# A change to a kernel

A Trainium2 kernel in raw Bass. Each change is traced through the code before it is run; then its result is given, and at the end why.

## The inputs

From the reference program:

~~~python
D_MODEL = 1024
BATCH = 1
SEQ = 256
DEPTH = 2
N_MIXERS = 2
N_A = (DEPTH + 1) // 2
N_B = DEPTH // 2
EPS = 1e-6
A_HEADS = 4
A_DQK = D_MODEL // 8
A_DV = D_MODEL // 4
A_CHUNK = 64
A_TOK = 2 * A_HEADS * A_DQK + 2 * A_HEADS * A_DV + 2 * A_HEADS
B_HEADS = 16
B_KV_HEADS = 2
B_GROUP = B_HEADS // B_KV_HEADS
B_HD = D_MODEL // 16
B_WINDOW = 128
B_BLOCK = 128
B_TOK = (B_HEADS + 2 * B_KV_HEADS) * B_HD
ROT_DIM = B_HD // 4
ROPE_THETA = 500000.0
N_MEM = 256
M_HEADS = 4
M_HD = D_MODEL // 8
M_Q = M_HEADS * M_HD
A_IN = A_TOK + M_Q
B_IN = B_TOK + M_Q
A_OUT = A_HEADS * A_DV + M_Q
B_OUT = B_HEADS * B_HD + M_Q
D_FF = 256 * ((8 * D_MODEL // 3 + 255) // 256)
DEPTH_2 = 1
CHUNK = 64
SSD_EXPAND = 2
SSD_INNER = SSD_EXPAND * D_MODEL
SSD_HEAD_DIM = 64
SSD_HEADS = SSD_INNER // SSD_HEAD_DIM
SSD_GROUPS = 4
SSD_HPG = SSD_HEADS // SSD_GROUPS
SSD_STATE = 128
SSD_CONV = 4
SSD_XBC = SSD_INNER + 2 * SSD_GROUPS * SSD_STATE
SCONV_DIM = D_MODEL
SCONV_K = 3
def setup_inputs(seed=0):
    out = dict(first_inputs(seed))
    for name, value in second_inputs(seed + 1).items():
        if name != "x":
            out[name + "_2"] = value
    return out
def setup_inputs(seed=0):
    import zlib
    import numpy as np
    out = dict(_drawn_inputs(seed))
    spreads = {}
    factors = {'mem_norm_g': 8.0,
     'ffn2_norm_g': 2.892,
     'xa_q_norm_g': 8.0,
     'xa_k_norm_g': 8.0,
     'a_h_norm_g': 3.782,
     'b_q_norm_g': 8.0,
     'b_k_norm_g': 8.0,
     'b_sinks': 200.0,
     'ssd_conv_b_2': 30.692,
     'norm_mix_w_2': 3.495,
     'd_skip_2': 57.0,
     'ssd_norm_w_2': 41.845,
     'norm_ffn_w_2': 5.353}
    for name, (base, spread) in spreads.items():
        noise = np.random.default_rng([zlib.crc32(name.encode()), seed]).standard_normal(out[name].shape)
        drawn = base * np.exp(spread * noise) if base else spread * noise
        out[name] = __import__('jax').numpy.asarray(drawn.astype(out[name].dtype))
    for name, factor in factors.items():
        out[name] = (out[name] * factor).astype(out[name].dtype)
    return out
~~~

## The kernel

This version passes the check below. Parts that the changes do not touch are left out, as marked.

~~~python
from contextlib import ExitStack
import concourse.bass as bass
import numpy as np
from concourse import mybir
F32 = mybir.dt.float32
F32R = mybir.dt.float32r
I32 = mybir.dt.int32
U16 = mybir.dt.uint16
ALU = mybir.AluOpType
ACT = mybir.ActivationFunctionType
AXX = mybir.AxisListType.X
P = 128
T = 256
D = 1024
DT = D // P
FF = 2816
NI = FF // 256
RING = 3
UNIT = 2048
EPS = 1e-6
NEG = -1e30
A_HD, M_HD, B_HD = 128, 128, 64
A_TOK, A_GATES = 3080, 3072
B_TOK = 1280
# ... lines 25 to 30 stand in the diff
    def __call__(self, step):
        self.n += 1
        assert step not in self.found, step
        self.found[step] = self.n
        return 1
    def at(self, step):
        return self.known[step] if self.known else 1
def plan_units():
    first, opens = {}, []
# ... lines 40 to 46 stand in the diff
    add("mixa_out", "d" * (A_OUT // 256))
    add("ffn1", ffn)
    add("ffn2", ffn)
    add("mixb", "d" * 7)
# ... lines 51 to 65 left out
def build(nc, a, out, known=None):
    U, OPENS = plan_units()
# ... lines 68 to 70 left out
    vec, act_, pe_, pool_, root_ = (counts[e] for e in ("vec", "act", "pe", "pool", "root"))
    with ExitStack() as ctx:
        def sb(name, shape, dt=F32):
            return ctx.enter_context(nc.sbuf_tensor(name, shape, dt))
        def sem(name):
            return ctx.enter_context(nc.semaphore(name))
        w_raw = sb("w_raw", [P, RING, UNIT])
        w_hi = sb("w_hi", [P, RING, UNIT], F32R)
        w_lo = sb("w_lo", [P, RING, UNIT], F32R)
# ... lines 80 to 89 stand in the diff
        ident = sb("ident", [P, P])
        ones = sb("ones", [P, P])
        cols = sb("cols", [P, 3, P])
        mask = sb("mask", [P, 384])
# ... lines 94 to 98 left out
        gain_qk = sb("gain_qk", [P, 2])
        rope = band[:, 384:416].rearrange("p (k t) -> p k t", k=2)
        turn_q, turn_k = (band[:, 416 + 64 * k:480 + 64 * k].rearrange("p (k t d) -> p k t d", k=2, t=2) for k in range(2))
        gain_bq, gain_bk = band[:, 544:608], band[:, 608:672]
# ... lines 103 to 113 stand in the diff
        pos = KB(39, 1).bitcast(I32)[:, 0:2]
        sq_out = tiles(KB(0, 8), D)
        gate_s, h_s = tiles(KB(8, 2)), tiles(KB(10, 2))
# ... lines 117 to 129 left out
        w_split = sem("w_split")
        w_used = sem("w_used")
# ... lines 132 to 137 left out
        a_stored, nm_landed = (sem(n) for n in ("a_stored", "nm_landed"))
        rows_stored = sem("rows_stored")
        rows_landed = [sem(f"rows_landed{k}") for k in range(2)]
        acc_ready = sem("acc_ready")
        turned = sem("turned")
        fin_loaded = sem("fin_loaded")
        x_new = sem("x_new")
        xh_ready, xl_ready = sem("xh_ready"), sem("xl_ready")
# ... lines 146 to 151 stand in the diff
            v = w.rearrange("(k p) c -> p k c", p=P)[:, :, bass.ds(c, 256)]
# ... lines 153 to 162 left out
        def gu_src(f, half, i):
            gate, up, at, _ = FFNS[f]
            rows_ = slice(512 * half, 512 * half + 512)
            return tuple(w[rows_, :].rearrange("(k p) c -> p k c", p=P)[:, :, bass.ds(i * 256 + o, 256)] for w, o in ((gate, 0), (up, at)))
        def down_src(f, i):
            return d_src(FFNS[f][3], i * 256)
# ... lines 169 to 197 left out
        PHASES = [("mem", "mem", None), ("ffn0", "ffn0", None), ("mixa", "mix0", 0.5), ("ffn1", "ffn1", 1.0),
# ... lines 199 to 203 left out
        norm_of = {p[0]: (n, p[1], p[2]) for n, p in enumerate(PHASES)}
# ... lines 205 to 207 left out
        def quarters(n):
# ... lines 209 to 221 stand in the diff
            return ps[:, turn_bank(n, k), (k % 2) * T:(k % 2) * T + T]
        def normed_of(n):
            return (xg_hi, xg_lo) if n else (y_hi, y_lo)
        nth = {int(p[0][3:]): k for k, p in enumerate(q for q in PHASES if q[0].startswith("ffn"))}
        a_q, a_k = tiles(KB(0, 4)), tiles(KB(4, 4))
        a_nm, a_v = tiles(KB(8, 4)), tiles(KB(16, 8), D)
        a_e, a_s = tiles(KB(24, 6), 384), tiles(KB(30, 6), 384)
# ... lines 229 to 239 stand in the diff
        p_a, pt_a = tiles(KB(0, 8)), tiles(KB(8, 8))
# ... lines 241 to 274 left out
        s_gate = {("ga", tt): KB(16 + 4 * tt, 4) for tt in range(2)}
        s_gate.update({("gb", tt): g.rearrange("p a b -> p (a b)") for tt, g in enumerate((s_in, s_cv))})
        s_br = tiles(KB(32, 4), 512)
# ... lines 278 to 293 stand in the diff
        BANK.update({step: GB[i % 3] for i, step in enumerate(TURNS)})
        def query_r(b):
            return b_r[:, :, 4 * b:4 * b + 4]
        def half(b, h):
# ... lines 298 to 311 left out
        GATED_AT = {12: (0,), 14: (1,), 15: (2,), 17: (3,), 20: (4, 5), 21: (6, 7)}
# ... lines 313 to 320 stand in the diff
        a_spread = nc.dram_tensor("mixer_rows", (4, T), F32).ap()
        block = ctx.enter_context(nc.Block())
        def mem_quarter(eng, q):
            c = slice(256 * q, 256 * q + 256)
            eng.dma_start(memin[:, :, c], a["mem"][0].rearrange("(k p) d -> p k d", p=P)[:, :, c]).then_inc(mem_loaded[q], 16)
        def key_piece(eng, j):
            dst = w_raw[:, j // 4, 512 * (j % 4):512 * (j % 4) + 512]
            eng.dma_start(dst, a["mem_w_kv"][P * j:P * j + P, 0:512]).then_inc(piece_landed[j // 4, j % 4], 16)
        @block.sync
        def _(sp):
            def load(u, src, i=0, split_cols=False):
                if isinstance(i, int) and u + 6 * i >= NU:
                    return
                if u >= RING:
                    sp.wait_ge(w_split, u - RING + 1 + 6 * i)
                raw = w_raw[:, u % RING, :]
                width = UNIT // len(src)
                for j, part in enumerate(src):
                    if split_cols:
                        dst = raw.rearrange("p (k c) -> p k c", k=4)[:, :, 256 * j:256 * j + 256]
                    else:
                        dst = raw[:, width * j:width * j + width].rearrange("p (k c) -> p k c", k=part.shape[1])
                    sp.dma_start(dst, part).then_inc(piece_landed[u, j] if u < 2 else w_landed[u % RING], 16)
            def load_gates(u, w):
                sp.wait_ge(w_split, u - RING + 1)
                raw = w_raw[:, u % RING, :].rearrange("p (k c) -> p k c", c=256)
                v = w.rearrange("(k p) c -> p k c", p=P)
                sp.dma_start(raw[:, :, 0:32], v[:, :, A_GATES:A_GATES + 32]).then_inc(w_landed[u % RING], 16)
                sp.dma_start(raw[:, :, 32:256], v[:, :, A_GATES + 4:A_GATES + 228]).then_inc(w_landed[u % RING], 16)
# ... lines 350 to 356 stand in the diff
                gate_up(0, 0)
                gate_up(1, 0)
# ... lines 359 to 371 stand in the diff
                sp.wait_ge(pool_done, pool_.at("rows 0"))
                for at, ap, n, tile in vec_rows[2:]:
                    w = ap.shape[1]
                    for c in range(0, P, w):
                        sp.dma_start(rows[at:at + n, tile, c:c + w], ap).then_inc(loaded, 16)
                for j in range(2):
                    sp.dma_start(gate_bias[:, j:j + 1], a["a_gate_b"][0][4 * j:4 * j + 4].unsqueeze(1)).then_inc(loaded, 16)
# ... lines 379 to 396 left out
            def mixa():
# ... lines 398 to 413 left out
            def mixb():
# ... lines 415 to 422 left out
            def ssd():
# ... lines 424 to 472 left out
        def _(pool):
# ... lines 474 to 491 left out
            def mixb():
# ... lines 493 to 496 left out
            def mixa():
# ... lines 498 to 508 left out
            def ssd():
# ... lines 510 to 522 left out
            def ffn(f):
                base = (NI - 1) * nth[f]
                def cut(i):
                    for tt in range(2):
                        pool.wait_ge(ffn_h, 2 * (NI * nth[f] + i) + tt + 1)
                        pool.tensor_copy(h_words[:, :, tt::2], h_s[:, tt].bitcast(U16).rearrange("p (b c w) -> p w b c", w=2, c=P)).then_inc(ffn_cut, 1)
                def join(i):
# ... lines 530 to 541 stand in the diff
                elif name in ("mixa", "mixb", "ssd"):
                    {"mixa": mixa, "mixb": mixb, "ssd": ssd}[name]()
        @block.scalar
        def _(act):
            roots = [0]
            def round_(u, i=0):
                if isinstance(i, int) and u + 6 * i >= NU:
                    return
                act.wait_ge(w_landed[u % RING], 32 * (u // RING + (u % RING == 2)) + 64 * i)
                if u >= RING:
                    act.wait_ge(w_used, u - RING + 1 + 6 * i)
                act.activation(w_hi[:, u % RING, :], w_raw[:, u % RING, :], ACT.Copy).then_inc(w_rounded, 1)
# ... lines 554 to 601 left out
            def ffn(f, n, gain):
# ... lines 603 to 605 left out
                else:
# ... lines 607 to 614 left out
                    for j in range(2):
                        act.wait_ge(pe_done, pe_.at("M kT"))
                        act.activation(mem_k[:, 2 * j:2 * j + 2], tiles(ps[:, j, :]), ACT.Copy).then_inc(act_done, act_(f"M kT {j}"))
                if f:
# ... lines 619 to 654 stand in the diff
                def columns(k):
                    act.wait_ge(pe_done, pe_.at(f"M turn {k // 2}"))
                    act.activation(y_hi[:, k], block_of(n, k), ACT.Identity, scale=col(gain, k)).then_inc(xh_ready, 1)
                for j, ks in enumerate(KEY_ORDER):
# ... lines 659 to 666 left out
                for tt in range(2):
                    act.wait_ge(rs_vec, root_.at(f"norm {n}") + 3)
                    act.wait_ge(w_used, u + 2)
                    act.activation(key_rows[:, 512 * tt:512 * tt + 512], ps[:, 4 + tt, :], ACT.Identity,
                                   scale=mem_r[:, tt:tt + 1]).then_inc(act_done, act_(f"M k {tt}"))
# ... lines 672 to 694 left out
            def mixa(n, gain):
# ... lines 696 to 1022 left out
        def _(dve):
            roots = [0]
            def split(u, i=0):
                if isinstance(i, int) and u + 6 * i >= NU:
                    return
                s = u % RING
                dve.wait_ge(w_rounded, u + 1 + 6 * i)
                dve.tensor_tensor(w_lo[:, s, :], w_raw[:, s, :], w_hi[:, s, :].bitcast(F32),
                                  ALU.subtract).then_inc(w_split, 1)
# ... lines 1032 to 1107 left out
            def evac(dst, u, i=0, scale=1.0, r=None, at=None):
                dve.wait_ge(w_used, u + 1 + 6 * i)
                dve.scalar_tensor_tensor(out=dst, in0=tiles(ps[:, bank(u) if at is None else at, :]), scalar=scale, in1=wide(rstd[:, :] if r is None else r),
                                         op0=ALU.mult, op1=ALU.mult).then_inc(drained[u % RING], 1)
            def ffn(f, n, gain, factor):
                u = U[f"ffn{f}"]
                if f:
                    norm(n, gain, factor, u)
# ... lines 1116 to 1163 stand in the diff
                    dve.wait_ge(xh_ready, k + 1)
                    dve.scalar_tensor_tensor(out=y_lo[:, k], in0=block_of(n, k), scalar=col(gain, k), in1=y_hi[:, k].bitcast(F32),
                                             op0=ALU.mult, op1=ALU.subtract).then_inc(xl_ready, 1)
                for j, ks in enumerate(KEY_ORDER):
# ... lines 1168 to 1199 left out
            def rope_angles():
# ... lines 1201 to 1206 left out
                for j, shift in ((1, 0.0), (0, 0.25)):
# ... lines 1208 to 1217 left out
                    src = ang
# ... lines 1219 to 1413 left out
                        dve.tensor_tensor(b_s[:, h % 8], ps[:, BANK["S", h], 0:384], window[:, :], ALU.add).then_inc(vec_done, vec(f"B s {h}"))
# ... lines 1415 to 1635 left out
                            dve.scalar_tensor_tensor(out=s_merged[:, tt, 512 * g:512 * g + 512], in0=s_gate["ga", tt][:, 512 * g:512 * g + 512], scalar=1.0,
                                                     in1=ps[:, A_BANK[g][tt], :], op0=ALU.add, op1=ALU.mult).then_inc(vec_done, vec(f"S am {g} {tt}"))
# ... lines 1638 to 1770 left out
        def _(pe):
            def block_passes(dst, wsl, w_at, xh, xl, start, stop, inc=None):
                s = wsl
                hi, lo = w_hi[:, s, w_at:w_at + P], w_lo[:, s, w_at:w_at + P]
# ... lines 1775 to 1778 left out
            def row_passes(dst, xh, xl, s, at, start, stop, width=512, tile=None):
                hi, lo = w_hi[:, s, at:at + width], w_lo[:, s, at:at + width]
                if tile is not None:
                    pe.wait_ge(xh_ready, tile + 1)
                pe.matmul(dst, xh, hi, start=start, stop=False, skip_group_check=True)
                pe.matmul(dst, xh, lo, start=False, stop=False, skip_group_check=True)
                if tile is not None:
# ... lines 1786 to 1792 stand in the diff
                    pe.wait_ge(drained[s], fills[u] - 1 + 2 * i)
                order = [(n, off, k) for n, off in enumerate(offs) for k in range(8)]
                if norm is not None:
# ... lines 1796 to 1810 left out
            def norm_pair(u, norm):
# ... lines 1812 to 1823 left out
                for h in range(2):
                    ks = range(4 * h, 4 * h + 4)
# ... lines 1826 to 1863 left out
            def gate_up(u, half_, it=0, norm=None, first=None):
                s = u % RING
                pe.wait_ge(w_split, u + 1 + 6 * it)
                for tt in range(2):
                    if first is not None:
                        pe.wait_ge(ffn_h, first + tt)
                    for k in range(4):
                        kt = 4 * half_ + k
                        tok = slice(tt * P, tt * P + P)
                        last = row_passes(ps[:, 4 + tt, :], xg_hi[:, kt, tok], xg_lo[:, kt, tok], s, 512 * k, kt == 0, kt == 7,
                                          tile=8 * norm + kt if norm is not None and tt == 0 else None)
                    if half_ and tt == 0:
                        last.then_inc(ffn_gu, 1)
                    if norm is not None and norm > 1 and half_ == 0 and tt == 0:
                        turn(norm, 2)
                        turn(norm, 3)
                last.then_inc(w_used, 1)
# ... lines 1881 to 1890 left out
            def d_unit(u, it=0, Y=None, y0=0, start=False, norm=None, hidden=None):
                s = u % RING
                yh, yl = Y or (y_hi, y_lo)
                pe.wait_ge(w_split, u + 1 + 6 * it)
                for j, (tt, h) in enumerate(quarters(norm or 0)):
                    tok = slice(tt * P, tt * P + P)
                    if j == 3 and norm == len(PHASES) - 1:
                        pe.wait_ge(vec_done, vec.at("F partial"))
                        for c, dst in ((0, quarter(tt, h)[:, 0:256]), (256, ps[:, STAT, 0:256])):
                            for k in range(2):
                                last = row_passes(dst, yh[:, y0 + k, tok], yl[:, y0 + k, tok], s, k * D + 512 * h + c,
                                                  c == 256 and k == 0, k == 1, width=256)
                            if c == 0:
                                last.then_inc(acc_ready, 1)
                        continue
                    for k in range(2):
                        last = row_passes(quarter(tt, h), yh[:, y0 + k, tok], yl[:, y0 + k, tok], s, k * D + 512 * h,
                                          start and k == 0, k == 1)
                    if norm is not None and j < 3:
                        last.then_inc(acc_ready, 1)
                    if norm is not None and norm < len(PHASES) - 1 and j in (1, 2):
                        turn(norm, j - 1)
                    if hidden and j == 1:
                        hidden()
                last.then_inc(w_used, 1)
# ... lines 1916 to 1928 left out
            def ffn(f, n):
# ... lines 1930 to 1942 left out
                def hidden(i):
                    pe.wait_ge(ffn_h, 2 * (NI * nth[f] + i) + 2)
                    for fb in range(2):
# ... lines 1946 to 1974 stand in the diff
                    if j:
                        row_unit(u + 3, (6, 7), (y_hi, y_lo), 4, False, True)
                    else:
                        for k in range(4):
                            if k < 2:
                                pe.wait_ge(vec_done, vec.at(f"split half {u + 2}"))
# ... lines 1981 to 2385 left out
    half = B_HD // 8
# ... lines 2387 to 2401 left out
~~~

## The check

Each version is built for the chip and then run in the instruction-level simulator with its race detector on. The run must end, and the outputs must be finite and agree with the reference within bounds. A version can fail by a data race, a semaphore race, a deadlock, NaN or inf, wrong values, a read of memory that it has not written, or a refusal by the build. The simulator fills memory that was never written with NaN and refuses most reads of bytes that still belong to an earlier tile.

## Change 1, to the kernel above

~~~diff
--- before.py
+++ after.py
@@ -25,6 +25,15 @@
 A_OUT = 1536
 SSD_XBC, SSD_DT, SSD_SB, SSD_SC, SSD_SX, SSD_GA, SSD_GB = 2048, 5120, 5152, 6176, 7200, 8224, 9248
 SETS = {"lnexp": "natural_log_exp_and_others", "silu": "silu_and_others", "exp": "exp_and_others"}
+PAIR = 7
+def gate_at(i, half):
+    if i < PAIR + 2:
+        return half if i == 0 else 3 * PAIR + 1 if i == PAIR + 1 else 3 * i - 1 + half
+    return 3 * i - (3 if i == PAIR + 2 else 2) + half
+def down_at(i):
+    if i == NI - 1:
+        return 3 * NI - 2
+    return 3 * i + (4 if i < PAIR - 1 else 5 if i < PAIR + 1 else 3)
 class Count:
     def __init__(self, known):
         self.n, self.known, self.found = 0, known, {}
@@ -40,7 +49,7 @@
     def add(name, pattern):
         first[name] = len(opens)
         opens.extend(c == "g" for c in pattern)
-    ffn = "d" * (3 * NI)
+    ffn = "d" * (3 * NI - 1)
     add("mem", "dddd")
     add("ffn0", ffn)
     add("mixa", "ggggg" + "d" * 10)
@@ -80,10 +89,11 @@
         x = sb("x", [P, 2, D])
         xg_hi = sb("xg_hi", [P, DT, T], F32R)
         xg_lo = sb("xg_lo", [P, DT, T], F32R)
+        y_at = nc.sbuf_base
         y_hi = sb("y_hi", [P, 16, T], F32R)
         y_lo = sb("y_lo", [P, 16, T], F32R)
-        rstd = sb("rstd", [P, T])
-        r2 = sb("r2", [P, T])
+        row_r = sb("row_r", [P, 2, T])
+        rstd, r2 = row_r[:, 0], row_r[:, 1]
         norms = sb("norms", [P, 12])
         mem_r = sb("mem_r", [P, 2])
         ssq, rn_v, rn_y, rn_t, rcol = norms[:, 0:4], norms[:, 4:6], norms[:, 6:8], norms[:, 8:10], norms[:, 10:12]
@@ -103,11 +113,16 @@
         small = sb("small", [P, 64])
         mem_k = sb("mem_k", [P, 4, T])
         mem_v = sb("mem_v", [P, 2, 512])
+        scr_at = nc.sbuf_base
         scr = sb("scr", [P, 14336])
+        y_raw = nc.alloc_sbuf_tensor_at("y_raw", [P, 32, T], F32, offset=y_at)
+        scr_r = nc.alloc_sbuf_tensor_at("scr_r", [P, 14336], F32R, offset=scr_at)
         ps = ctx.enter_context(nc.psum_tensor("ps", [P, 8, 512], F32))
         STAT = 7
         def KB(at, size):
             return scr[:, int(at * 256):int((at + size) * 256)]
+        def KBR(at, size):
+            return scr_r[:, int(at * 256):int((at + size) * 256)]
         def tiles(ap, n=T):
             return ap.rearrange("p (k t) -> p k t", t=n)
         rows, early = tiles(KB(12, 1.5), P), KB(13.5, 0.5)[0:24]
@@ -146,6 +161,7 @@
         squared, stat_done = sem("squared"), sem("stat_done")
         rs_vec, rs_act = sem("rs_vec"), sem("rs_act")
         ffn_gu, ffn_silu, ffn_h, ffn_ht, ffn_hh, ffn_hl = (sem(n) for n in ("ffn_gu", "ffn_silu", "ffn_h", "ffn_ht", "ffn_hh", "ffn_hl"))
+        t_landed = [sem(f"t_landed{k}") for k in range(4)]
         ffn_cut, ffn_back, ffn_joined = (sem(n) for n in ("ffn_cut", "ffn_back", "ffn_joined"))
         vec_done, act_done, pe_done, pool_done = (sem(n) for n in ("vec_done", "act_done", "pe_done", "pool_done"))
         def g_src(w, c):
@@ -209,13 +225,15 @@
             return QUARTERS if n < len(PHASES) - 1 else ((0, 0), (0, 1), (1, 0), (1, 1))
         def quarter(tt, half):
             return ps[:, 2 * half + tt, :]
+        def bank(u):
+            return 4 + (u + sum(u > U[f"ffn{f}"] + 3 * NI - 2 for f in range(5))) % RING
         def turn_bank(n, k):
             name = PHASES[n][0]
             if n < 2:
                 return k // 2
             if name.startswith("ffn"):
                 return 6 + k // 2 % 2
-            return (4 + (U[{"ssd": "dt"}.get(name, name)] + 2) % RING, STAT)[k // 2 % 2]
+            return (bank(U[{"ssd": "dt"}.get(name, name)] + 2), STAT)[k // 2 % 2]
         def block_of(n, k):
             if n == 0:
                 return ps[:, (0, 1, 2, 3, 6, STAT, 0, 1)[k], (k // 6) * T:(k // 6) * T + T]
@@ -229,11 +247,21 @@
         a_o = tiles(KB(36, 8), D)
         a_den = KB(24, 1)
         a_rows = tiles(KB(48, 8))
+        flat = "p k t -> p (k t)"
+        t_lo = [y_hi[:, 4:12].rearrange(flat), y_lo[:, 4:12].rearrange(flat), KBR(0, 8), KBR(24, 8)]
+        t_raw = [y_raw[:, 4:12].rearrange(flat), y_raw[:, 20:28].rearrange(flat), KB(0, 8), KB(24, 8)]
+        t_hi = [KBR(at, 8) for at in (32, 32, 40, 40)]
+        T1, T3, T2, T4 = range(4)
+        x_sum = tiles(KB(40, 8))
+        s_raw, s_lo = tiles(KB(48, 8), 512), tiles(KBR(48, 8), 512)
+        s_hi = [y[:, at:at + 2].rearrange(flat) for y in (y_hi, y_lo) for at in (12, 14)]
+        snap = [KB(22, 2), KB(12, 2), KB(14, 2), row_r.rearrange("p k t -> p (k t)")]
+        M1, U2, U3, M5 = range(4)
         GI, GF, GL, LOGF, CUM, GU, GM, GE = range(8)
         a_h = tiles(KB(24, 8), D)
         a_squares = tiles(KB(44, 8))
         u_col = small[:, 0:8]
-        GA = [4 + (U["mixa"] + k) % RING for k in range(3)]
+        GA = [bank(U["mixa"] + k) for k in range(3)]
         MA = min(GA[2], GA[0])
         PAIRS = ((GA[1], STAT), (GA[2], GA[0]))
         xq_a, xq_arows, xsq_arows = tiles(KB(44, 4)), tiles(KB(36, 4), 512), tiles(KB(40, 4), 512)
@@ -278,16 +306,16 @@
         s_merged = tiles(KB(36, 8), D)
         r_half = sb("r_half", [P, 2])
         def gate_bank(g, tt):
-            return (4 + (U["ga"] + tt) % RING) if g == 0 else (2, 4 + (U["ga"] + 2) % RING)[tt]
+            return bank(U["ga"] + tt) if g == 0 else (2, bank(U["ga"] + 2))[tt]
         A_BANK = ((0, 3), (1, 2))
-        B_BANK = tuple(tuple(4 + (U["sproj"] - k) % RING if k else 7 for k in ks) for ks in ((3, 2), (1, 0)))
+        B_BANK = tuple(tuple(bank(U["sproj"] - k) if k else 7 for k in ks) for ks in ((3, 2), (1, 0)))
         ssd_small = sb("ssd_small", [P, 274])
         dt_bias, a_log = ssd_small[0:32, 0:1], ssd_small[0:32, 1:2]
         d_col, d_all = ssd_small[:, 2:18], ssd_small[:, 18:50]
         dt_col = ssd_small[:, 50:114]
         bias_col = ssd_small[:, 114:210]
         rise_col = ssd_small[:, 210:274].rearrange("p (b h) -> p h b", b=2)
-        GB = [4 + (U["mixb"] + k) % RING for k in range(3)]
+        GB = [bank(U["mixb"] + k) for k in range(3)]
         Q_BANKS = ((GB[0], GB[1]), (GB[2], STAT))
         TURNS = [(kind, 4 * b + h) for kind, b in (("T", 0), ("S", 2), ("T", 1), ("S", 3), ("T", 2), ("T", 3)) for h in range(4)]
         BANK = {("S", h): (0, 1, 2, 3, GB[0], GB[1], 2, 3)[h] for h in range(8)}
@@ -313,8 +341,6 @@
         SQUARED_AT = {13: (0,), 15: (1,), 16: (2,), 18: (3,), 21: (4, 5), 22: (6, 7)}
         def conv_tile(c):
             return 16 + 2 * c if c < 4 else 2 * (c - 4)
-        def bank(u):
-            return 4 + u % RING
         def wide(ap, n=2):
             return ap.unsqueeze(1).broadcast_to([ap.shape[0], n, ap.shape[1]])
         A_rows = nc.dram_tensor("ssd_decay_rows", (32, T), F32).ap()
@@ -350,7 +376,13 @@
             def ffn(f):
                 u = U[f"ffn{f}"]
                 def gate_up(half, i):
-                    load(u + (3 * i - 1 if i else 0) + half, gu_src(f, half, i), split_cols=True)
+                    load(u + gate_at(i, half), gu_src(f, half, i), split_cols=True)
+                def down(i):
+                    load(u + down_at(i), down_src(f, i))
+                def block(k, half):
+                    j, part = half, gu_src(f, *((0, PAIR), (0, PAIR + 1), (1, PAIR + 1), (1, PAIR))[k])[half]
+                    dst = t_raw[k].rearrange("p (k c) -> p k c", k=4)[:, :, 256 * j:256 * j + 256]
+                    sp.dma_start(dst, part).then_inc(t_landed[k], 16)
                 def turn_back(i):
                     sp.wait_ge(ffn_cut, 2 * ((NI - 1) * nth[f] + i) + 2)
                     sp.dma_start_transpose(out=h_back, in_=h_sent).then_inc(ffn_back, 16)
@@ -359,13 +391,36 @@
                 gate_up(0, 1)
                 if f == 0:
                     small_inputs()
-                for i in range(1, NI):
+                for i in range(1, PAIR):
                     gate_up(1, i)
-                    load(u + 3 * i + 1, down_src(f, i - 1))
+                    down(i - 1)
+                    if i == 1:
+                        sp.wait_ge(w_used, u + 1)
+                    if i < 5:
+                        block(i - 1, 0)
+                    gate_up(0, i + 1)
+                    turn_back(i - 1)
+                    if i < 5:
+                        block(i - 1, 1)
+                gate_up(1, PAIR)
+                gate_up(1, PAIR + 1)
+                down(PAIR - 1)
+                turn_back(PAIR - 1)
+                gate_up(0, PAIR + 2)
+                gate_up(1, PAIR + 2)
+                down(PAIR)
+                down(PAIR + 1)
+                turn_back(PAIR)
+                if PAIR + 3 < NI:
+                    gate_up(0, PAIR + 3)
+                turn_back(PAIR + 1)
+                for i in range(PAIR + 3, NI):
+                    gate_up(1, i)
+                    down(i - 1)
                     if i < NI - 1:
                         gate_up(0, i + 1)
                     turn_back(i - 1)
-                load(u + 3 * NI - 1, down_src(f, NI - 1))
+                down(NI - 1)
                 if f == 4:
                     sp.dma_start(fin_gain, a["final_norm_w_2"].partition_broadcast(P)).then_inc(fin_loaded, 16)
             def small_inputs():
@@ -530,12 +585,31 @@
                     pool.wait_ge(ffn_back, 16 * (base + i + 1))
                     pool.tensor_copy(KB(20, 2).bitcast(U16).rearrange("p (b t w) -> p w b t", w=2, t=P),
                                      h_back.rearrange("p (w b) t -> p w b t", w=2)).then_inc(ffn_joined, 1)
+                def x_sums():
+                    pool.wait_ge(xl_ready, 8 * (norm_of[f"ffn{f}"][0] + 1))
+                    for k in range(0, 8, 2):
+                        pool.tensor_tensor(x_sum[:, k:k + 2], xg_hi[:, k:k + 2].bitcast(F32), xg_lo[:, k:k + 2].bitcast(F32),
+                                           ALU.add).then_inc(pool_done, pool_(f"X {f} {k}"))
+                def s_sums():
+                    a11, a12, a21, a22 = (x_sum[:, 4 * h:4 * h + 4, P * tt:P * tt + P] for tt in range(2) for h in range(2))
+                    s1, s2, s3, s4 = (tiles(s_raw[:, j], P) for j in range(4))
+                    pool.wait_ge(pool_done, pool_.at(f"X {f} 6"))
+                    pool.tensor_tensor(s1, a21, a22, ALU.add).then_inc(pool_done, pool_(f"S1 {f}"))
+                    pool.tensor_tensor(s3, a11, a21, ALU.subtract).then_inc(pool_done, pool_(f"S3 {f}"))
+                    pool.wait_ge(pool_done, pool_.at(f"S1 {f}"))
+                    pool.tensor_tensor(s2, s1, a11, ALU.subtract).then_inc(pool_done, pool_(f"S2 {f}"))
+                    pool.wait_ge(pool_done, pool_.at(f"S2 {f}"))
+                    pool.tensor_tensor(s4, a12, s2, ALU.subtract).then_inc(pool_done, pool_(f"S4 {f}"))
                 cut(0)
                 join(0)
                 for i in range(1, NI - 1):
                     cut(i)
                     pool.wait_ge(ffn_hl, NI * nth[f] + i)
                     join(i)
+                    if i == 1:
+                        x_sums()
+                    if i == 2:
+                        s_sums()
             for name, _, _ in PHASES[:-1]:
                 if name.startswith("ffn"):
                     ffn(int(name[3:]))
@@ -619,36 +693,92 @@
                     root(rn_y, rn_v)
                     act.preload_act_table_set(SETS["silu"])
                 act.wait_ge(rs_vec, root_.at(f"norm {n}") + 3)
-                def silu(g, i, tt, it=0):
-                    if tt == 0:
-                        act.wait_ge(ffn_gu, NI * nth[f] + i + 1)
-                    else:
-                        act.wait_ge(w_used, g + 2 + 6 * it)
-                    act.activation(gate_s[:, tt], ps[:, 4 + tt, 0:256], ACT.Silu, scale=rcol[:, tt:tt + 1]).then_inc(ffn_silu, 1)
+                def silu(i, tt, src=None):
+                    if src is None:
+                        if tt == 0:
+                            act.wait_ge(ffn_gu, (NI - 2) * nth[f] + (i + 1 if i < PAIR else i - 1))
+                        else:
+                            act.wait_ge(w_used, u + gate_at(i, 1) + 1)
+                    if i and i + NI * nth[f]:
+                        act.wait_ge(ffn_h, 2 * (NI * nth[f] + i - 1) + tt + 1)
+                    act.activation(gate_s[:, tt], ps[:, 4 + tt, 0:256] if src is None else src[:, 0:256], ACT.Silu, scale=rcol[:, tt:tt + 1]).then_inc(ffn_silu, 1)
                 def hidden_high(i, p):
                     act.wait_ge(ffn_joined, (NI - 1) * nth[f] + i + 1)
                     act.activation(y_hi[:, 2 * p:2 * p + 2], h_t, ACT.Copy).then_inc(ffn_hh, 1)
-                def step(g, i, p, it=0, last=False):
-                    round_(g + 2, it)
-                    hidden_high(i - 1, 1 - p)
-                    round_(g + 3, it)
+                def step(i, last=False):
+                    v = u + gate_at(i, 0)
+                    round_(v + 2)
+                    hidden_high(i - 1, (i - 1) % 2)
+                    if i == 4:
+                        t_high(T1, f"T1 {f}")
+                    if i == 5:
+                        s_high()
+                    round_(v + 3)
                     for tt in range(2):
-                        silu(g, i, tt, it)
-                    round_(g + 4, it)
+                        silu(i, tt)
+                    if i == 5:
+                        t_high(T2, f"T2 {f}")
+                    round_(v + 4)
                     if last:
                         act.wait_ge(ffn_ht, nth[f] + 1)
-                        act.activation(y_hi[:, 2 * p:2 * p + 2], tiles(ps[:, 6, :]), ACT.Copy).then_inc(ffn_hh, 1)
-                silu(u, 0, 0)
+                        act.activation(y_hi[:, 2 * (i % 2):2 * (i % 2) + 2], tiles(ps[:, 6, :]), ACT.Copy).then_inc(ffn_hh, 1)
+                def t_high(k, made):
+                    act.wait_ge(vec_done, vec.at(made))
+                    if k == T2:
+                        act.wait_ge(pool_done, pool_.at(f"S4 {f}"))
+                    act.activation(t_hi[k], t_raw[k], ACT.Copy).then_inc(act_done, act_(f"T hi {f} {k}"))
+                def s_high():
+                    act.wait_ge(pool_done, pool_.at(f"S4 {f}"))
+                    for j in range(4):
+                        act.activation(s_hi[j], s_raw[:, j], ACT.Copy).then_inc(act_done, act_(f"S hi {f} {j}"))
+                def taken(k, bank_):
+                    act.activation(snap[k], ps[:, bank_, :], ACT.Copy).then_inc(act_done, act_(f"snap {f} {k}"))
+                def pair():
+                    n = u + gate_at(PAIR, 0)
+                    round_(n + 2)
+                    act.wait_ge(w_used, n + 1)
+                    taken(M1, 6)
+                    act.wait_ge(pe_done, pe_.at(f"M5 {f}"))
+                    t_high(T3, f"T3 {f}")
+                    taken(M5, 7)
+                    act.wait_ge(pe_done, pe_.at(f"M6 {f}"))
+                    taken(U2, 6)
+                    t_high(T4, f"T4 {f}")
+                    hidden_high(PAIR - 1, (PAIR - 1) % 2)
+                    round_(n + 3)
+                    round_(n + 4)
+                    act.wait_ge(vec_done, vec.at(f"C11 {f}"))
+                    silu(PAIR, 0, snap[M1])
+                    round_(n + 5)
+                    act.wait_ge(pe_done, pe_.at(f"M7 {f}"))
+                    taken(U3, 6)
+                    act.wait_ge(vec_done, vec.at(f"C21 {f}"))
+                    silu(PAIR, 1, snap[U3])
+                    silu(PAIR + 1, 0, snap[U2])
+                    silu(PAIR + 1, 1, snap[M5])
+                    i = PAIR + 2
+                    round_(n + 6)
+                    hidden_high(i - 2, i % 2)
+                    round_(n + 7)
+                    for tt in range(2):
+                        silu(i, tt)
+                    hidden_high(i - 1, (i - 1) % 2)
+                    round_(n + 8)
+                    round_(n + 9)
+                silu(0, 0)
                 round_(u + 3)
-                silu(u, 0, 1)
-                step(u + 2, 1, 1)
-                step(u + 5, 2, 0)
+                silu(0, 1)
+                step(1)
+                step(2)
                 if f == 1:
                     act.wait_ge(vec_done, vec.at("sine 0"))
                     for j in range(2):
                         act.activation(rope[:, j], rope[:, j], ACT.Sin).then_inc(act_done, act_(f"rope {j}"))
-                for i in range(3, NI):
-                    step(u + 3 * i - 1, i, i % 2, last=i == NI - 1)
+                for i in range(3, PAIR):
+                    step(i)
+                pair()
+                for i in range(PAIR + 3, NI):
+                    step(i, last=i == NI - 1)
             def mem(n, gain):
                 u = U["mem"]
                 act.wait_ge(vec_done, vec.at("mem gain"))
@@ -1116,48 +1246,112 @@
                 token_root(n)
                 if f == 0:
                     split(u + 2)
-                def product(i):
-                    for tt in range(2):
-                        dve.wait_ge(ffn_silu, 2 * (NI * nth[f] + i) + tt + 1)
-                        dve.scalar_tensor_tensor(out=h_s[:, tt], in0=ps[:, 4 + tt, 256:512], scalar=rcol[:, tt:tt + 1], in1=gate_s[:, tt],
-                                                 op0=ALU.mult, op1=ALU.mult).then_inc(ffn_h, 1)
+                def product(i, tt, src=None):
+                    dve.wait_ge(ffn_silu, 2 * (NI * nth[f] + i) + tt + 1)
+                    if i > PAIR:
+                        dve.wait_ge(ffn_cut, 2 * ((NI - 1) * nth[f] + i - 1) + tt + 1)
+                    dve.scalar_tensor_tensor(out=h_s[:, tt], in0=ps[:, 4 + tt, 256:512] if src is None else src[:, 256:512], scalar=rcol[:, tt:tt + 1],
+                                             in1=gate_s[:, tt], op0=ALU.mult, op1=ALU.mult).then_inc(ffn_h, 1)
                 def hidden_low(i, p, h=None):
                     dve.wait_ge(ffn_hh, NI * nth[f] + i + 1)
                     dve.tensor_tensor(y_lo[:, 2 * p:2 * p + 2], h_t if h is None else h, y_hi[:, 2 * p:2 * p + 2].bitcast(F32),
                                       ALU.subtract).then_inc(ffn_hl, 1)
                 extra = rope_angles() if f == 1 else iter(())
-                def step(g, i, p, it=0, more=False, last=False):
-                    split(g + 2, it)
+                def step(i, more=False, last=False):
+                    v, p = u + gate_at(i, 0), i % 2
+                    split(v + 2)
                     hidden_low(i - 1, 1 - p)
                     if more:
                         next(extra, None)
-                    split(g + 3, it)
-                    product(i)
+                    if i == 3:
+                        t_sum(T1, T3, T1, "T1")
+                    if i == 4:
+                        t_sum(T3, T2, T3, "T3")
+                    if i == 5:
+                        t_sum(T4, T4, T2, "T4")
+                    if i == 6:
+                        t_low(T2)
+                    split(v + 3)
+                    for tt in range(2):
+                        product(i, tt)
                     if more:
                         next(extra, None)
                     if last:
                         hidden_low(i, p, tiles(ps[:, 6, :]))
-                    split(g + 4, it)
+                    if i == 4:
+                        t_sum(T2, T2, T1, "T2")
+                    if i == 5:
+                        t_low(T1)
+                    if i == 6:
+                        s_low_()
+                    split(v + 4)
                     if more:
                         next(extra, None)
-                product(0)
+                def t_sum(out, first, second, name):
+                    for k in (first, second):
+                        dve.wait_ge(t_landed[k], 32 * (nth[f] + 1))
+                    if name != "T1":
+                        dve.wait_ge(vec_done, vec.at({"T3": f"T1 {f}", "T2": f"T3 {f}", "T4": f"T2 {f}"}[name]))
+                    dve.tensor_tensor(t_raw[out], t_raw[first], t_raw[second],
+                                      ALU.subtract).then_inc(vec_done, vec(f"{name} {f}"))
+                def t_low(k):
+                    dve.wait_ge(act_done, act_.at(f"T hi {f} {k}"))
+                    dve.tensor_tensor(t_lo[k], t_raw[k], t_hi[k].bitcast(F32), ALU.subtract).then_inc(vec_done, vec(f"T lo {f} {k}"))
+                def s_low_():
+                    for j in range(4):
+                        dve.wait_ge(act_done, act_.at(f"S hi {f} {j}"))
+                        dve.tensor_tensor(s_lo[:, j], s_raw[:, j], s_hi[j].bitcast(F32), ALU.subtract).then_inc(vec_done, vec(f"S lo {f} {j}"))
+                def pair():
+                    n = u + gate_at(PAIR, 0)
+                    split(n + 2)
+                    t_low(T3)
+                    t_low(T4)
+                    dve.wait_ge(w_used, n + 2)
+                    dve.wait_ge(act_done, act_.at(f"snap {f} {M1}"))
+                    dve.tensor_tensor(snap[M1], ps[:, 4, :], snap[M1], ALU.add).then_inc(vec_done, vec(f"C11 {f}"))
+                    hidden_low(PAIR - 1, (PAIR - 1) % 2)
+                    split(n + 3)
+                    product(PAIR, 0, snap[M1])
+                    dve.wait_ge(w_used, n + 3)
+                    dve.wait_ge(act_done, act_.at(f"snap {f} {U2}"))
+                    dve.tensor_tensor(snap[U2], ps[:, 7, :], snap[U2], ALU.add).then_inc(vec_done, vec(f"C12 {f}"))
+                    split(n + 4)
+                    dve.wait_ge(act_done, act_.at(f"snap {f} {U3}"))
+                    dve.tensor_tensor(snap[M5], snap[U3], snap[M5], ALU.add).then_inc(vec_done, vec(f"C22 {f}"))
+                    dve.wait_ge(pe_done, pe_.at(f"M4 {f}"))
+                    dve.wait_ge(vec_done, vec.at(f"C22 {f}"))
+                    dve.tensor_tensor(snap[U3], ps[:, 5, :], snap[U3], ALU.add).then_inc(vec_done, vec(f"C21 {f}"))
+                    product(PAIR, 1, snap[U3])
+                    product(PAIR + 1, 0, snap[U2])
+                    product(PAIR + 1, 1, snap[M5])
+                    split(n + 5)
+                    i = PAIR + 2
+                    split(n + 6)
+                    hidden_low(i - 2, i % 2)
+                    split(n + 7)
+                    for tt in range(2):
+                        product(i, tt)
+                    hidden_low(i - 1, (i - 1) % 2)
+                    split(n + 8)
+                    split(n + 9)
+                product(0, 0)
+                product(0, 1)
                 split(u + 3)
-                step(u + 2, 1, 1, more=f == 1)
+                step(1, more=f == 1)
                 if f == 0:
                     dve.wait_ge(pe_done, pe_.at("vectors"))
                     dve.tensor_copy(cols[:, 0, N_EARLY:], ps[:, STAT, N_EARLY:P]).then_inc(vec_done, vec("cols 0"))
                     dve.tensor_copy(cols[:, 1:, :], ps[:, STAT, P:3 * P].rearrange("p (a b) -> p a b", a=2)).then_inc(vec_done, vec("cols"))
                     dve.wait_ge(vec_done, vec.at("cols"))
                     gains()
-                step(u + 5, 2, 0, more=True)
+                step(2, more=True)
                 for _ in extra:
                     pass
-                bodies = (NI - 3) // 2
-                with dve.Fori(0, bodies - 1) as b:
-                    step(u + 8, 2 * b + 3, 1, b)
-                    step(u + 11, 2 * b + 4, 0, b)
-                step(u + 8 + 6 * (bodies - 1), NI - 2, 1)
-                step(u + 11 + 6 * (bodies - 1), NI - 1, 0, last=True)
+                for i in range(3, PAIR):
+                    step(i)
+                pair()
+                for i in range(PAIR + 3, NI):
+                    step(i, last=i == NI - 1)
             def mem(n, gain, factor):
                 u = U["mem"]
                 def columns(k):
@@ -1786,7 +1980,7 @@
                     pe.wait_ge(xl_ready, tile + 1)
                 return pe.matmul(dst, xl, hi, start=False, stop=stop, skip_group_check=True)
             def g_unit(u, i=0, X=None, kt0=0, offs=(0, P), into=None, norm=None, opens=True, ready=None):
-                s, b = u % RING, 4 + (u if into is None else into) % RING
+                s, b = u % RING, bank(u if into is None else into)
                 xh, xl = X or (xg_hi, xg_lo)
                 pe.wait_ge(w_split, u + 1 + 6 * i)
                 if opens and fills[u] > 1:
@@ -1946,29 +2140,60 @@
                         for tt in range(2):
                             last = pe.transpose(ps[:, 6, fb * T + tt * P:fb * T + tt * P + P], h_s[:, tt, fb * P:fb * P + P], ident[:, :])
                     last.then_inc(ffn_ht, 1)
-                def down(v, i, p, it=0, **kw):
+                def down(i, **kw):
                     pe.wait_ge(ffn_hl, NI * nth[f] + i + 1)
-                    d_unit(v, it, y0=2 * p, **kw)
+                    d_unit(u + down_at(i), y0=2 * (i % 2), **kw)
                 def taken(i):
                     return 2 * (NI * nth[f] + i) + 1
-                for i in (1, 2):
-                    gate_up(u + 3 * i - 1, 0, first=taken(i - 1))
-                    gate_up(u + 3 * i, 1)
+                def block(bank_, xh, xl, hi, lo, start):
+                    for k in range(4):
+                        c = slice(512 * k, 512 * k + 512)
+                        pe.matmul(ps[:, bank_, :], xh[:, k], hi[:, c], start=start and k == 0, stop=False, skip_group_check=True)
+                        pe.matmul(ps[:, bank_, :], xh[:, k], lo[:, c], start=False, stop=False, skip_group_check=True)
+                        last = pe.matmul(ps[:, bank_, :], xl[:, k], hi[:, c], start=False, stop=k == 3, skip_group_check=True)
+                    return last
+                def weights(v):
+                    pe.wait_ge(w_split, v + 1)
+                    return w_hi[:, v % RING], w_lo[:, v % RING]
+                def x_block(tt, half_):
+                    return tuple(x_[:, 4 * half_:4 * half_ + 4, P * tt:P * tt + P] for x_ in (xg_hi, xg_lo))
+                def t_block(k):
+                    pe.wait_ge(vec_done, vec.at(f"T lo {f} {k}"))
+                    return t_hi[k], t_lo[k]
+                def s_block(j):
+                    pe.wait_ge(vec_done, vec.at(f"S lo {f} {j}"))
+                    return tiles(s_hi[j], P), tiles(s_lo[:, j], P)
+                def pair():
+                    n = u + gate_at(PAIR, 0)
+                    block(6, *x_block(0, 0), *weights(n), True).then_inc(w_used, 1)
+                    block(7, *s_block(0), *t_block(T1), True).then_inc(pe_done, pe_(f"M5 {f}"))
+                    pe.wait_ge(act_done, act_.at(f"snap {f} {M1}"))
+                    block(6, *s_block(1), *t_block(T2), False).then_inc(pe_done, pe_(f"M6 {f}"))
+                    pe.wait_ge(ffn_h, taken(PAIR - 1) + 1)
+                    block(4, *x_block(0, 1), *weights(n + 1), True).then_inc(w_used, 1)
+                    pe.wait_ge(act_done, act_.at(f"snap {f} {M5}"))
+                    block(7, *s_block(3), *weights(n + 2), False).then_inc(w_used, 1)
+                    pe.wait_ge(act_done, act_.at(f"snap {f} {U2}"))
+                    block(6, *s_block(2), *t_block(T3), False).then_inc(pe_done, pe_(f"M7 {f}"))
+                    block(5, *x_block(1, 1), *t_block(T4), True).then_inc(pe_done, pe_(f"M4 {f}"))
+                    down(PAIR - 1)
+                    pe.wait_ge(vec_done, vec.at(f"C21 {f}"))
+                    gates(PAIR + 2)
+                    down(PAIR)
+                    down(PAIR + 1)
+                def gates(i, first=None):
+                    gate_up(u + gate_at(i, 0), 0, first=first)
+                    gate_up(u + gate_at(i, 1), 1)
+                for i in range(1, PAIR):
+                    gates(i, taken(i - 1))
                     if f == 0 and i == 1:
                         pe.wait_ge(act_done, act_.at("M kT 1"))
-                    down(u + 3 * i + 1, i - 1, (i - 1) % 2, start=i == 1)
-                bodies = (NI - 3) // 2
-                with pe.Fori(0, bodies - 1) as b:
-                    for j in range(2):
-                        gate_up(u + 8 + 3 * j, 0, b, first=taken(2 * b + 2 + j))
-                        gate_up(u + 9 + 3 * j, 1, b)
-                        down(u + 10 + 3 * j, 2 * b + 2 + j, j, b)
-                v = u + 6 * (bodies - 1)
-                for j in range(2):
-                    gate_up(v + 8 + 3 * j, 0, first=taken(NI - 3 + j))
-                    gate_up(v + 9 + 3 * j, 1)
-                    down(v + 10 + 3 * j, NI - 3 + j, j, hidden=(lambda: hidden(NI - 1)) if j else None)
-                down(u + 3 * NI - 1, NI - 1, 0, norm=n + 1)
+                    down(i - 1, start=i == 1)
+                pair()
+                for i in range(PAIR + 3, NI):
+                    gates(i, taken(i - 1))
+                    down(i - 1, hidden=(lambda: hidden(NI - 1)) if i == NI - 1 else None)
+                down(NI - 1, norm=n + 1)
             def mem(n):
                 u = U["mem"]
                 def value_unit(j):
~~~

### Trace

1. Hunks, in order.
- `gate_at` / `down_at`: unit indices of an FFN with `PAIR = 7`; the pattern shrinks from 33 to 32 units.
- `y_raw`, `scr_r`: overlays on `y_hi`/`y_lo` and on `scr`; `rstd`, `r2` become views of `row_r`.
- `t_landed[0..3]`: four new semaphores. `bank(u)` adds one per FFN already finished; GA, GB, `gate_bank`, `B_BANK`, `g_unit` use it.
- `t_*`, `s_*`, `x_sum`, `snap`: new scratch names.
- Sync: four `block` loads, unrolled order. Pool: `x_sums`, `s_sums`. Scalar, vector, tensor: `pair()` for blocks 7 and 8, on banks 4 to 7; the `Fori` loops go.

2. Unit numbering, NI = 11. `gate_at`: i=0 → 0,1; i=1 → 2,3; i=6 → 17,18; i=7 → 20,21; i=8 half 1 → 22; i=9 → 24,25; i=10 → 28,29. `down_at`: 0→4, 5→19, 6→23, 7→26, 8→27, 9→30, 10→31. Every index from 0 to 31 occurs once. The sync queue issues 20, 21, 22, 23, 24, 25, 26, 27, 28, 29, 30, 31 in that order. The tensor queue raises `w_used` for 20, 21, 22, then `down(6)`=23, gates 24 and 25, 26, 27. The orders agree.

3. Does 32 units break the slot-to-bank tie? 32 mod 3 is 2, so slots move against the old layout. `bank` adds 1 for `u > U + 31`, restoring the old banks. `evac` raises `drained[u % RING]` and `g_unit` waits on `drained[s]`, both by slot; within a mixer the slot-to-bank map is fixed. Uses of a bank number in left-out lines cannot be examined.

4. Algebra. `block` lands B11, B12, B22, B21 in `t_raw[0..3]`, and `T1, T3, T2, T4 = range(4)`. T1 = B12−B11, T3 = B22−B12, T2 = B22−T1, and the fourth is B21−T2, the negative of Winograd's T4. Pool makes S1 = a21+a22, S2 = S1−a11, S3 = a11−a21, S4 = a12−S2. C11 = bank 4 (A12·B21) + M1. Bank 6 becomes M1+M6 = U2, then U2+M7 = U3. Bank 7 becomes M5+M3, so C12 = U2 + bank 7. C22 = U3+M5, and C21 = U3 + bank 5, where bank 5 is minus M4. All signs fit. `silu` and `product` take C11, C21 for block 7 and C12, C22 for block 8, as required.

5. Accumulating after a snapshot. M1 opens bank 6 with start true; M6 and M7 use start false. The Trainium skill's PSUM page allows a synchronised read in the middle of a group, and a matmul without the first flag adds where bits are set. M6 waits for `snap M1`, M7 for `snap U2`, M3 for `snap M5`. No reader meets a writer in banks 6 and 7.

6. Banks 4 and 5. M2 waits for `taken(PAIR - 1) + 1`, which is 14 at nth 0, so both products of block 6 are done. M4 follows on the same queue. `gates(PAIR + 2)` has no `first`, but waits for `C21`; that `vec_done` count includes C11, C12 and C22, so every bank read has ended.

7. In-place aliases. T3 overwrites raw 1 after waiting for T1, T2 overwrites raw 2 after T3, and T4 waits for T2. `t_low(T1)` is in step 5, after T2 read raw 0 in step 4; `t_low(T2)` is in step 6, after T4 read raw 2. `t_hi[T3]` reuses KB 32 only after M5, which waited for `T lo T1`. T2's high part takes KB 40 from `x_sum` after `S4`; T4's takes it after M6. Each overwrite has its wait.

8. Could `block` DMAs hit live data? Slots 4 to 11 of y belonged to the earlier phase; `w_used >= u + 1` shows the tensor queue past it. KB(0,8) also serves `sq_out`: block 2 follows `turn_back(1)`, which needs `product(1)` and hence `rcol`, made after the squares. Hidden tiles use y slots 0 to 3 and `s_hi` uses 12 to 15, disjoint from 4 to 11. `pos` at KB 39 is clobbered by `t_hi`, but only in step 4, after the `for _ in extra` loop; `a_o` in `mixa` covers that KB too, so a value kept from FFN 0 was never possible. The scratch of `rope_angles` is left out.

9. Deadlock, walked through the pair with n = u+20. `round_(n+2)` needs unit 19, used. M1 needs split 20, in step 6. M5 needs `T lo T1` and `S lo 0`, from steps 5 and 6. The scalar queue then makes T3's high part, snapshots M5, waits M6, snapshots U2, makes T4's. M6 needs only `snap M1` and `T lo T2`. The vector queue can then run both `t_low`s. `hidden_high(6)` needs `turn_back(6)`, behind load 23, which needs split 20. `round_(24)` needs M2, `round_(25)` needs M3; neither waits on the scalar queue's later work. `turn_back(7)` sits behind load 27, needing split 24, which precedes C22. `turn_back(8)` sits behind load 28, needing split 25, after `product(8, 1)`; that waits only on `cut(7)`, which follows `join(6)`. The chain advances.

10. Does `h_s` survive? `product(7)` follows `hidden_low(6)`, which implies `cut(6)`; for i > 7 an explicit `ffn_cut` wait exists: i=8, tt=0 asks for 15 at nth 0, the first increment of `cut(7)`. `gate_s` has a new `ffn_h` wait in `silu`. `cut(8)` follows `join(7)`, so the transpose has read `h_sent`.

11. Counters. `ffn_gu` rises 9 times per FFN (blocks 0 to 6, 9, 10): i=9 asks for 8, i=10 for 9. `t_landed[k]` gains 32 per FFN and is awaited as `32 * (nth + 1)`. `ffn_hl` and `ffn_hh` still count 11. `x_sums` waits `xl_ready` at 8·(n+1), matching `8 * norm + kt`.

12. Same-engine reads. Pool waits on X before S1, S1 before S2, S2 before S4. `product(7, 0)` reads C11 behind `ffn_silu`, which followed `vec C11`; C22 likewise lies under the `C21` count. No GPSIMD instruction touches PSUM, and new float32r operands are written as float32r by ACT or DVE. Net SBUF growth is nil: `row_r` replaces two equal tensors.

13. Weighing: no printed line gives a fault. The riskiest new access is M6's accumulation into bank 6, closed by the `snap M1` wait; the remaining doubt is left-out code that may tie a bank to a slot, or rope scratch under `x_sum`. A pass is forecast.

Verdict before the run: it passes the check (chance of passing: 73 in 100).

### Result

The version passed the check. It also gave the right result on a Trainium2 chip.

## Why change 1 passed

A near version failed with a data race:

~~~text
RaceCondition: Single-core race (core 0)
WRITE(w_raw) without proper synchronization with prior op WRITE(w_raw) that updates w_landed1 to 368, but this WRITE only waited on w_landed1 >= 352. Both are SDMA packets (numbered per (queue, engine) ring, over the whole run, in the order their producers registered them): prior is packets on HWDGE queue of SP (qSPDynamicHW) engines 0,1,2,3,4,5,6,7,8,9,10,11,12,13,14,15 (#117 on engine 0); current is packets on HWDGE queue of SP (qSPDynamicHW) engines 0,1,2,3,4,5,6,7,8,9,10,11,12,13,14,15 (#121 on engine 0): same ring (engine 0), but no packet from #117 up to (not including) #121 carries DMB  [cut]
[cut]
~~~

From that version to this one (the hunks that bear on the fault; 7 others are left out):

~~~diff
--- before.py
+++ after.py
@@ -32,4 +32,6 @@
     return 3 * i - (3 if i == PAIR + 2 else 2) + half
 def down_at(i):
+    if i == NI - 1:
+        return 3 * NI - 2
     return 3 * i + (4 if i < PAIR - 1 else 5 if i < PAIR + 1 else 3)
 class Count:
~~~

The easiest place to break was the renumbering of an FFN to 32 units (`"d" * (3 * NI - 1)`). `if i == NI - 1: return 3 * NI - 2` puts the last down unit at 31, so indices 0 to 31 each occur once and the next phase opens at 32.

The near version lacks that line: `down_at(10)` gives 33, past the pattern. `mem` has four units, so ffn0 starts at 4, its last down load is unit 37, and `mixa` starts at 36, making its second unit also 37. Both use slot 1 and the same wait, `w_split` at 35, so nothing orders the second load after the first.

The message fits. Slot 1 units 4, 7, …, 34 are 11 loads of 32, giving 352; the first part of unit 37 raises 368. Packet 117 is likely that part, 118 its partner, 119 and 120 unit 36, and 121 the `mixa` load. The message does not name the units.

The rule comes from the message: a second write to those bytes needs a wait on the first. The Trainium skill's DMA page likewise says one queue does not order two DMAs. The message concerns `w_raw` in SBUF, so the PSUM bank numbers that `bank(u)` gives do not enter it.

The trace in hindsight. The forecast was right. Step 2 decided it: all of 0 to 31 occur once, which is what the near version breaks (it skips 31 and uses 33), and the order is the same on the sync and tensor queues.

Two phrases in step 9 are false. "M6 needs only `snap M1` and `T lo T2`": `s_block(1)` also waits for `S lo 1`, made in step 6. "that waits only on `cut(7)`": `product(8, 1)` also waits for `ffn_silu`, 18 at nth 0, besides `ffn_cut` at 16. Neither changes the outcome.

Steps 3, 8 and 13 left doubts on left-out code, a bank tied to a slot and rope scratch; the pass in simulator and on chip shows no failure from them in these runs.

To carry over. When a change renumbers units in a shared ring of DMA slots, list every index a phase loads and check that they fill exactly its declared count, since an index past the end shares slot and wait with the next phase's load.
